# A change to a kernel

A Trainium2 kernel in raw Bass. Each change is traced through the code before it is run; then its result is given, and at the end why.

## The inputs

From the reference program:

~~~python
D_MODEL = 1024
BATCH = 1
SEQ = 256
DEPTH = 2
D_MIX = D_MODEL
HG_HEADS = 4
HG_WIDTH = D_MIX // 4
HG_HEAD_DIM = HG_WIDTH // HG_HEADS
HG_KEY_DIM = 64
HG_CHUNK = 16
LRU_WIDTH = D_MIX // 4
LRU_BLOCKS = 4
LRU_BLOCK_DIM = LRU_WIDTH // LRU_BLOCKS
CONV_WIDTH = 4
LRU_C = 8.0
DA_WIDTH = D_MIX - HG_WIDTH - LRU_WIDTH
DA_HEADS = 4
DA_HEAD_DIM = DA_WIDTH // (2 * DA_HEADS)
Q_BLOCK = 128
D_FF = 3584
N_EXPERTS = 8
TOP_K = 2
N_DENSE = (DEPTH + 1) // 2
N_MOE = DEPTH // 2
DN_ALPHA = (2.0 * DEPTH) ** 0.25
DN_BETA = (8.0 * DEPTH) ** -0.25
EPS = 1e-5
PROJ_SIZES = (HG_HEADS * HG_KEY_DIM, HG_HEADS * HG_KEY_DIM, HG_WIDTH, HG_WIDTH,
              LRU_WIDTH, LRU_WIDTH, DA_WIDTH, DA_WIDTH, DA_WIDTH)
PROJ_SPLITS = tuple(sum(PROJ_SIZES[:i + 1]) for i in range(len(PROJ_SIZES) - 1))
D_PROJ = sum(PROJ_SIZES)
kernel_name = 'hybrid_hgrn2_rglru_diffattn_moe_deepnorm'
~~~

The reference program's inputs, by name, type and shape:

~~~text
x: float32 [1, 256, 1024]
w_in: float32 [2, 1024, 3072]
w_out: float32 [2, 1024, 1024]
hg_lb_logits: float32 [2, 256]
hg_norm_g: float32 [2, 256]
lru_conv_w: float32 [2, 4, 256]
lru_conv_b: float32 [2, 256]
lru_wa: float32 [2, 4, 64, 64]
lru_ba: float32 [2, 256]
lru_wx: float32 [2, 4, 64, 64]
lru_bx: float32 [2, 256]
lru_lambda: float32 [2, 256]
da_lq1: float32 [2, 64]
da_lk1: float32 [2, 64]
da_lq2: float32 [2, 64]
da_lk2: float32 [2, 64]
da_norm_g: float32 [2, 512]
ln1_g: float32 [2, 1024]
ln1_b: float32 [2, 1024]
ln2_g: float32 [2, 1024]
ln2_b: float32 [2, 1024]
ffn_wg: float32 [1, 1024, 3584]
ffn_wu: float32 [1, 1024, 3584]
ffn_wd: float32 [1, 3584, 1024]
router_w: float32 [1, 1024, 8]
moe_wg: float32 [1, 8, 1024, 3584]
moe_wu: float32 [1, 8, 1024, 3584]
moe_wd: float32 [1, 8, 3584, 1024]
~~~

## The kernel

This version passes the check below. Parts that the changes do not touch are left out, as marked.

~~~python
import math
from contextlib import ExitStack
import concourse.bass as bass
from concourse import mybir
P = 128
SLOT_RAW = 3
SLOT_SPLIT = 3
AHEAD = 3
PIECE = 2048
FAR = -3.0e38
def decoder_trunk(nc, x, w_in, w_out, hg_lb_logits, hg_norm_g, lru_conv_w, lru_conv_b, lru_wa, lru_ba,
                  lru_wx, lru_bx, lru_lambda, da_lq1, da_lk1, da_lq2, da_lk2, da_norm_g,
# ... lines 13 to 16 left out
    _, SEQ, D = x.shape
    DEPTH = w_in.shape[0]
# ... lines 19 to 31 left out
    DA_HEADS, DA_DIM, HG_DIM = 4, 64, 64
# ... lines 33 to 50 left out
    C_LB, C_HGN, C_CW, C_CB, C_BA, C_BX, C_LAM, C_DAN, N_VEC = 0, 4, 8, 24, 28, 32, 36, 40, 48
    ctx = ExitStack()
    with ctx:
# ... lines 54 to 71 left out
        ident = sb("ident", [P, P])
        ident_alpha = sb("ident_alpha", [P, P])
        iota_row = sb("iota_row", [P, P])
        before = sb("before", [P, P], bf16)
# ... lines 76 to 84 left out
        vec_rows = sb("vec_rows", [N_VEC, P])
        vec = sb("vec", [P, N_VEC])
# ... lines 87 to 91 left out
        lam_sum = sb("lam_sum", [1, 2 * DEPTH])
        lam_one = sb("lam_one", [1, DEPTH])
        lam_neg = sb("lam_neg", [P, DEPTH])
        lb = sb("lb", [P, DEPTH, 2])
        lb_rest = sb("lb_rest", [P, DEPTH, 2])
        lb_tmp = sb("lb_tmp", [P, 8])
        decay = sb("decay", [P, 2 * DEPTH])
        decay_neg = sb("decay_neg", [P, 2 * DEPTH])
        soft = sb("soft", [P, 4, 2 * DEPTH])
# ... lines 101 to 106 left out
        with ExitStack() as mixer_only:
# ... lines 108 to 121 left out
            logf = mb("logf", [P, 2 * SEQ])
# ... lines 123 to 130 left out
            lam_rows = hv[0:1, :, :].rearrange("p t n -> p (t n)").rearrange("p (k n) -> p k n", k=4)
# ... lines 132 to 134 left out
            lgate, lgelu, lt = shared[:, 1, :], shared[:, 2, :], shared[:, 3, :]
            lr, li, la = run[0], lx[:, :, 3:3 + SEQ], logf
            lt2 = lt.rearrange("p (c t) -> p c t", c=2)
            hgate = logf[:, :].rearrange("p (t n) -> p t n", t=TB)
# ... lines 139 to 197 left out
        bank = [ctx.enter_context(nc.psum_tensor(f"bank{k}", [P, 512], f32)) for k in range(8)]
# ... lines 199 to 204 left out
        vec_in, gate_in, lam_in, norm_in, rw_in, stored = [
            sem(n) for n in "vec_in gate_in lam_in norm_in rw_in stored".split()]
        consts, consts2, lam_taken, vecT_done, vec_done, lam_exp, lam_done, lamB_done, lx_blank = [
            sem(n) for n in "consts consts2 lam_taken vecT_done vec_done lam_exp lam_done lamB_done lx_blank".split()]
# ... lines 209 to 213 left out
        xc_ready, gates_done, act_lru, tanh_done, root_in, root_done, gelu_in, gelu_sig, lru_out, lru_hi = [
            sem(n) for n in ("xc_ready gates_done act_lru tanh_done root_in root_done gelu_in gelu_sig "
# ... lines 216 to 222 left out
        soft_ready, decay_done, var_done, ln_std = [sem(n) for n in "soft_ready decay_done var_done ln_std".split()]
# ... lines 224 to 233 left out
        dve_step, act_step, pool_step = sem("dve_step"), sem("act_step"), sem("pool_step")
# ... lines 235 to 282 left out
        def hid_cols(k):
            return slice(256 * (k // 2) + k % 2, 256 * (k // 2 + 1), 2)
        block = ctx.enter_context(nc.Block())
        @block.sync
        def _(sp):
            def load(c, src, turns=0, reuse=True):
                slot, _, _, n = ring(c, turns)
                if reuse:
                    sp.wait_ge(lo_ready, n - SLOT_RAW + 1)
                dst = raw[slot][:, :].rearrange("p (c n) -> p c n", c=src.shape[1])
                sp.dma_start(dst, src).then_inc(full[slot], 16)
            def load_router():
                sp.dma_start(rw[:, :, :], router_w[0].rearrange("(c p) e -> p c e", p=P)).then_inc(rw_in, 16)
            def load_mixer(l):
                for j in range(NCOL):
                    if l == 0 and j == 0:
                        for t in range(TB):
                            sp.dma_start(xres[:, t, :], x[0, t * P:(t + 1) * P, :]).then_inc(x_in[t], 16)
# ... lines 301 to 306 stand in the diff
                        load_up(MOE0, 0, 0, 0, 0, True, ((j - 5) // 2,))
                for j, q in enumerate(OUT_ORDER):
                    load(MIX0[l] + NCOL + j, out_v[l, q])
            def load_piece(c, i, src, flat=False, first=False):
# ... lines 311 to 313 left out
                if not first or k >= 2 * RING + ONCE:
                    sp.wait_ge(used, c + N_FFN * i - RING + 1)
                elif k >= RING + ONCE:
                    sp.wait_ge(used, c - RING - ONCE + 1)
                elif k >= RING:
                    where, landed = once_w[once_of(c, i)], got_once[once_of(c, i)]
                    if k == RING:
                        sp.wait_ge(used, MIX0[1] + NCOL)
                    elif k == RING + SLOT_SPLIT + 2:
                        sp.wait_ge(mix_lo, 4 * DEPTH)
                    elif k == RING + SLOT_SPLIT + 3:
                        sp.wait_ge(dpv_done, DEPTH)
                    else:
                        sp.wait_ge(used, MOE0 + min(k - RING - 3, 0))
                elif AHEAD <= k < AHEAD + SLOT_RAW:
                    sp.wait_ge(lo_ready, c - AHEAD - SLOT_RAW + 1)
                elif AHEAD + SLOT_RAW <= k < AHEAD + SLOT_RAW + 2:
                    sp.wait_ge(score_done, 3 * DEPTH)
                    sp.wait_ge(mix_lo, 4 * (DEPTH - 1) + 1)
                elif k == AHEAD + SLOT_RAW + 2:
                    sp.wait_ge(wT_done, 3 * DEPTH)
                elif AHEAD + SLOT_RAW + 3 <= k < RING - 1:
                    sp.wait_ge(used, MOE0 + min(k - RING + 3, 0))
                elif k == RING - 1:
                    sp.wait_ge(logit_done, TB)
                dst = where if flat else where.rearrange("p (c n) -> p c n", c=src.shape[1])
                sp.dma_start(dst, src).then_inc(landed, 16)
# ... lines 341 to 369 left out
            with sp.Fori(0, FB) as fb:
# ... lines 371 to 395 left out
            sp.wait_ge(items_done, 1)
            n_first = sp.value_load(item_i[0:1, 0:1], min_val=1, max_val=1 + OVER)
            def expert(col):
                return sp.value_load(item_i[0:1, bass.ds(col + 1, 1)], min_val=0, max_val=E - 1)
# ... lines 400 to 404 left out
            with sp.Fori(0, n_first) as i:
# ... lines 406 to 412 left out
            for q in range(2 * TB):
                sp.wait_ge(x_ready, 2 * TB * (2 * DEPTH - 1) + q + 1)
                cols = slice(q % 2 * 512, (q % 2 + 1) * 512)
                sp.dma_start(out[0, q // 2 * P:(q // 2 + 1) * P, cols], xres[:, q // 2, cols]).then_inc(stored, 16)
            sp.wait_ge(stored, 16 * 2 * TB)
        @block.gpsimd
        def _(pool):
            count = [0]
            def step(ins):
                count[0] += 1
                ins.then_inc(pool_step, 1)
                pool.wait_ge(pool_step, count[0])
# ... lines 425 to 428 left out
            step(pool.memset(ident[:, :], 0.0))
            pool.affine_select(out=ident[:, :], in_=ident[:, :], pattern=[[-1, P]], compare_op=ALU.not_equal,
                               fill=1.0, base=0, channel_multiplier=1).then_inc(consts, 1)
            def load_gates():
                for g, t in ((lru_wa, gate_a), (lru_wx, gate_x)):
                    step(pool.memset(t[:, :, :, :], 0.0))
                    view = g.rearrange("l (c h) i j -> h i (l c) j", h=2)
                    for h in range(2):
                        rows = slice(64 * h, 64 * h + 64)
                        dst = t[rows, :, :, 64 * h:64 * h + 64].rearrange("p l c j -> p (l c) j")
                        pool.dma_start(dst, view[h]).then_inc(gate_in, 16)
            def load_norm(n):
                g, b = ((ln1_g, ln1_b), (ln2_g, ln2_b))[n % 2]
                pool.dma_start(norm_gb[:, 0, :], g[n // 2:n // 2 + 1, :].to_broadcast((P, D))).then_inc(norm_in, 16)
                pool.dma_start(norm_gb[:, 1, :], b[n // 2:n // 2 + 1, :].to_broadcast((P, D))).then_inc(norm_in, 16)
            pool.memset(lx[:, :, 0:3], 0.0).then_inc(lx_blank, 1)
            for n in range(2 * DEPTH):
                if n:
# ... lines 447 to 449 left out
                    load_norm(n)
                    continue
                step(pool.memset(eps[:, :], EPS))
                step(pool.tensor_scalar(ident_alpha[:, :], ident[:, :], ALPHA, None, ALU.mult))
                step(pool.memset(ones[:, :], 1.0))
                step(pool.memset(all_ones[:, :], 1.0))
# ... lines 456 to 462 stand in the diff
                    nb = P // (2 * h)
                    odd = pair_f[:, m, :].rearrange("p (b two h) -> p b two h", two=2, h=h)[:, :, 1, :]
                    step(pool.memset(odd, 1.0))
                    select(odd, [[-2 * h, nb], [0, h]], ALU.is_ge, 0, 1)
# ... lines 467 to 472 left out
                step(pool.iota(tie[:, :], pattern=[[-1, E]], base=E - 1, channel_multiplier=0,
                               allow_small_or_imprecise_dtypes=True))
                step(pool.memset(tie[:, 0:1], 64.0 * SEQ))
                step(pool.memset(before[:, :], 1.0))
# ... lines 477 to 483 stand in the diff
                step(pool.tensor_scalar(soft[:, 2, :], soft[:, 1, :], 1.0 / 19, 1.0 / 17, ALU.mult, ALU.add))
                for k in range(15, 0, -2):
                    step(pool.tensor_tensor(soft[:, 2, :], soft[:, 2, :], soft[:, 1, :], ALU.mult))
                    step(pool.tensor_scalar(soft[:, 2, :], soft[:, 2, :], 1.0 / k, None, ALU.add))
                step(pool.tensor_tensor(soft[:, 2, :], soft[:, 2, :], soft[:, 0, :], ALU.mult))
                step(pool.tensor_scalar(soft[:, 2, :], soft[:, 2, :], -2.0, None, ALU.mult))
                step(pool.tensor_tensor(decay[:, :], soft[:, 2, :], soft[:, 3, :], ALU.add))
                for l in range(DEPTH):
                    lam_init = 0.8 - 0.6 * math.exp(-0.3 * l)
                    step(pool.tensor_scalar(da_g[:, 4 * l:4 * l + 4], vec[:, C_DAN + 4 * l:C_DAN + 4 * l + 4],
# ... lines 494 to 499 stand in the diff
                pe.matmul(o, a[0], b[0], start=first, stop=False, skip_group_check=True)
                pe.matmul(o, a[1], b[0], start=False, stop=False, skip_group_check=True)
                return pe.matmul(o, a[0], b[1], start=False, stop=last, skip_group_check=True)
            def piece(c, width, turns=0):
# ... lines 504 to 506 left out
            def keep_clock(k, times, width=512):
                for _ in range(times):
                    pe.matmul(bank[k][:, 0:width], zeros[:, :], keep[0][:, 0:width] if width > P else zeros[:, :],
                              start=True, stop=True)
# ... lines 511 to 517 left out
            def transpose_x(n):
                for q in range(2 * TB):
                    t, h = q // 2, q % 2
                    if n == 2 and q == TB:
                        keep_clock(3, 7)
# ... lines 523 to 525 left out
                    if n and q == TB + 1:
                        keep_clock(7 if n == 1 else 3, 5)
# ... lines 528 to 532 left out
                    for c in range(4):
                        last = pe.transpose(bank[q][:, c * P:(c + 1) * P],
                                            xres[:, t, (4 * h + c) * P:(4 * h + c + 1) * P], ident[:, :])
# ... lines 536 to 553 left out
            def route_x():
                def turn(q):
                    pe.wait_ge(x_ready, 2 * TB * (2 * DEPTH - 2) + q + 1)
                    for c in range(4):
                        last = pe.transpose(bank[q][:, c * P:(c + 1) * P],
                                            xres[:, q // 2, (4 * (q % 2) + c) * P:(4 * (q % 2) + c + 1) * P], ident[:, :])
# ... lines 560 to 567 left out
                keep_clock(7, 8)
# ... lines 569 to 573 left out
                keep_clock(7, 2)
# ... lines 575 to 578 left out
            def first_projection():
                w = [t[:, :].rearrange("p (c n) -> p c n", n=256) for t in (w_hi[0], w_lo[0])]
                for g in range(2):
                    o, s = bank[0][:, g * 256:(g + 1) * 256], slice(g * P, (g + 1) * P)
# ... lines 583 to 600 left out
            def second_projection():
                pe.wait_ge(hi_ready, 2)
                w = [t[:, :].rearrange("p (c n) -> p c n", n=256) for t in (w_hi[1], w_lo[1])]
                for g in range(2):
                    o, s = bank[1][:, g * 256:(g + 1) * 256], slice(g * P, (g + 1) * P)
# ... lines 606 to 639 left out
            def level(l, m):
# ... lines 641 to 648 left out
                for c in range(2):
                    if m == HG_LEVELS - 1:
                        for h in range(2):
                            r = slice(64 * h, 64 * h + 64)
# ... lines 653 to 655 left out
                    for t in range(TB):
                        q = 2 * t + c
                        s = slice(c * SEQ + t * P, c * SEQ + (t + 1) * P)
                        for h in range(2):
                            r = slice(64 * h, 64 * h + 64)
# ... lines 661 to 668 left out
            def lru_gates(l):
                pe.wait_ge(xc_ready, l + 1)
                pe.wait_ge(gate_in, 64)
                for k, g in enumerate((gate_a, gate_x)):
# ... lines 673 to 675 left out
                last.then_inc(gates_done, 1)
            def scores(l, r):
                if r == 0:
                    pe.wait_ge(taken, NCOL * l + 9)
                    pe.wait_ge(act_lru, l + 1)
                else:
                    pe.wait_ge(score_taken, 3 * l + r)
                for h in range(2 if r < 2 else DA_HEADS):
                    for m in range(2):
                        rows = slice(64 * m, 64 * m + 64)
# ... lines 686 to 734 left out
            def transpose_weights(k, w):
                for h in range(DA_HEADS):
                    last = pe.transpose(bank[k][:, h * P:(h + 1) * P], w[:, h, :], ident[:, :])
                last.then_inc(wT_done, 1)
            pe.wait_ge(consts, 1)
# ... lines 740 to 750 stand in the diff
                        pe.matmul(bank[7][:, 0:DEPTH], ones[0:1, :], lam_one[:, :], start=True,
                                  stop=True).then_inc(lamB_done, 1)
                    if j in (9, 10):
                        scores(l, j - 9)
# ... lines 755 to 770 left out
                for c in range(2):
                    for t in range(TB):
                        last = pe.transpose(bank[4][:, c * SEQ + t * P:c * SEQ + (t + 1) * P],
                                            hout[:, :].rearrange("p (t n) -> p t n", t=TB)[:, t, c * P:(c + 1) * P],
                                            ident[:, :])
# ... lines 776 to 792 left out
                for h in range(DA_HEADS):
                    for t in range(TB):
                        last = pe.transpose(bank[4 + h // 2][:, (h % 2) * SEQ + t * P:(h % 2) * SEQ + (t + 1) * P],
                                            dout[:, t, h * P:(h + 1) * P], ident[:, :])
# ... lines 797 to 848 left out
            keep_clock(7, 5)
# ... lines 850 to 856 left out
            keep_clock(3, 4)
# ... lines 858 to 890 left out
            def turn_full(n, wide=True):
                pe.wait_ge(m_h, n)
                for k in range(8 if wide else 4):
                    last = pe.transpose(bank[6 + k // 4][:, k % 4 * P:(k % 4 + 1) * P], hid[:, hid_cols(k)], ident[:, :])
                last.then_inc(m_T, 1)
            def turn_half(n, wide=True, to=2):
                pe.wait_ge(m_h, n)
                for k in range(4 if wide else 2):
                    last = pe.transpose(bank[to][:, k * P:(k + 1) * P], hid[:, hid_cols(k)], ident[:, :])
# ... lines 900 to 923 left out
            def take_pick(n):
                pe.wait_ge(m_gate, n)
                for t in range(TB):
                    pe.transpose(bank[3][:, t * P:(t + 1) * P], pick[:, t, :], ident[:, :])
# ... lines 928 to 948 left out
            def transpose_gathered_full(n):
                pe.wait_ge(m_xg_tok, n)
                for c in range(DC):
                    last = pe.transpose(bank[6 + c // 4][:, c % 4 * P:(c % 4 + 1) * P],
                                        xg_tok[:, c * P:(c + 1) * P], ident[:, :])
                last.then_inc(m_xgT, 1)
            def transpose_gathered_half(n):
                pe.wait_ge(m_xg_tok, n)
                for c in range(4):
                    last = pe.transpose(bank[7][:, c * P:(c + 1) * P], xg_tok[:, c * P:(c + 1) * P], ident[:, :])
# ... lines 959 to 965 left out
            def scatter_half(g):
                pe.wait_ge(m_y_half, g + 1)
                for t in range(TB):
                    for h in range(2):
                        rows = slice(HALF * h, HALF * h + HALF)
# ... lines 971 to 1013 left out
            def last_half(i, g):
                n = NB * i
                half_first(i)
                for t in range(TB):
                    for h in range(2):
                        pe.matmul(last_bank(t, h)[:, :], ident[:, :], xres[:, t, h * 512:(h + 1) * 512],
# ... lines 1020 to 1030 left out
                for t in range(TB):
                    for h in range(2):
                        rows = slice(HALF * h, HALF * h + HALF)
# ... lines 1034 to 1102 left out
        def _(act):
            count = [0]
            def step(ins):
                count[0] += 1
                ins.then_inc(act_step, 1)
                act.wait_ge(act_step, count[0])
# ... lines 1109 to 1114 left out
            def first_part(h):
                s = slice(h * 1024, (h + 1) * 1024)
                act.wait_ge(full[0] if h else first_in, 16)
                act.activation(w_hi[0][:, s], raw[0][:, s], ACT.Copy).then_inc(hi_ready if h else first_hi, 1)
            def load_vectors():
                rows = [(hg_lb_logits, C_LB, 4), (hg_norm_g, C_HGN, 4), (lru_conv_b, C_CB, 4), (lru_ba, C_BA, 4),
                        (lru_bx, C_BX, 4), (lru_lambda, C_LAM, 4), (da_norm_g, C_DAN, 8)]
                for v, at, n in rows:
# ... lines 1123 to 1130 stand in the diff
                    act.activation(xT_part(0, q), bank[q][:, :].rearrange("p (c t) -> p c t", c=4),
                                   ACT.Copy).then_inc(xT_hi_ready, 1)
            def x_whole_copy(q):
                act.wait_ge(xT_done, 2 * TB * (2 * DEPTH - 1) + q + 1)
                act.activation(x_whole_part(q), bank[q][:, :].rearrange("p (c t) -> p c t", c=4),
                               ACT.Copy).then_inc(x_whole, 1)
            def exps(l, m):
                act.wait_ge(rel_done, 8 * l + m)
                act.activation(rel[m % 2][:, :], rel[m % 2][:, :], ACT.Exp).then_inc(exp_done, 1)
            def norm_std(n, t):
                act.wait_ge(var_done, TB * n + t + 1)
                act.activation(std[:, t:t + 1], mean_var[:, t, 1:2], ACT.Sqrt, bias=eps[:, :]).then_inc(ln_std, 1)
            def softmax(l, r):
                act.wait_ge(max_done, 3 * l + r + 1)
                t, heads = round_heads(r)
                for m in range(2):
                    for h in heads:
                        k = 8 * t + 4 * m + h
                        v = (prob0, prob1)[t][:, m, h, :]
# ... lines 1150 to 1155 stand in the diff
                               bank[(6, 7, 5)[n]][:, :].rearrange("p (g h t) -> p g h t", g=2, h=2),
                               ACT.Copy).then_inc(wT_taken, 1)
            for l in range(DEPTH):
                if l == 0:
                    load_vectors()
                    xT_hi(0)
                    first_part(0)
# ... lines 1163 to 1169 stand in the diff
                    b3 = b[:, :].rearrange("p (t n) -> p t n", t=2)
                    kind = ORDER[j]
                    if kind == HQ:
                        act.activation(hq[:, :], b[:, :], ACT.Copy)
                        done = act.activation(sig[:, :], b[:, :], ACT.Sigmoid)
                    elif kind == HF:
                        act.activation(logf[:, :], b[:, :], ACT.Sigmoid)
                        done = act.activation(hk[:, :], b[:, :], ACT.Sigmoid, scale=-1.0)
                    elif kind == HI:
                        done = act.activation(hv[:, :, :], b3, ACT.Copy)
                    elif kind == HG:
                        act.activation(hgate, b3, ACT.Copy)
                        done = act.activation(hgate_sig, b3, ACT.Sigmoid)
# ... lines 1183 to 1186 left out
                    elif kind == LG:
# ... lines 1188 to 1190 left out
                        done = act.activation(lgelu, b[:, :], ACT.Square)
                    elif kind in (DQ, DQ + 1):
                        h = 2 * (kind - DQ)
                        done = act.activation(dq[:, h:h + 2, :], b3, ACT.Copy)
                    elif kind in (DK, DK + 1):
                        h = 2 * (kind - DK)
                        done = act.activation(dk[:, h:h + 2, :], b3, ACT.Copy)
# ... lines 1198 to 1208 stand in the diff
                    if j == 2:
                        exps(l, 1)
# ... lines 1211 to 1236 stand in the diff
                    if j == 8:
                        act.wait_ge(lru_out, l + 1)
                        act.activation(mixT_hi[:, 2 * SEQ:4 * SEQ], lr[:, :], ACT.Copy).then_inc(lru_hi, 1)
                    if j >= 10:
# ... lines 1241 to 1247 left out
                act.activation(head_r[:, :], head_ms[:, :], ACT.Sqrt, bias=eps[:, :],
                               scale=1.0 / HG_DIM).then_inc(hstd_done, 1)
# ... lines 1250 to 1253 left out
                for c in range(2):
                    last = act.activation(mixT_hi[:, c * SEQ:(c + 1) * SEQ], bank[4][:, c * SEQ:(c + 1) * SEQ],
                                          ACT.Copy, scale=vec[:, C_HGN + 2 * l + c:C_HGN + 2 * l + c + 1])
# ... lines 1257 to 1265 left out
                act.activation(head_r[:, :], head_r[:, :], ACT.Sqrt, bias=eps[:, :],
                               scale=1.0 / (2 * DA_DIM)).then_inc(dstd_done, 1)
                act.wait_ge(dT_done, l + 1)
                for h in range(DA_HEADS):
                    last = act.activation(mixT_hi[:, (4 + h) * SEQ:(5 + h) * SEQ],
                                          bank[4 + h // 2][:, (h % 2) * SEQ:(h % 2 + 1) * SEQ], ACT.Copy,
                                          scale=da_g[:, 4 * l + h:4 * l + h + 1])
# ... lines 1273 to 1312 left out
            act.activation(gates[:, 0, :], gates[:, 3, :], ACT.Exp).then_inc(gap_exp, 1)
# ... lines 1314 to 1356 left out
            def output_full(n, done):
                act.wait_ge(used, done)
                act.wait_ge(m_slot, n)
                for k in range(2):
                    act.activation(y_tok[:, k * 512:(k + 1) * 512], bank[4 + k][:, :], ACT.Copy,
                                   scale=gate_slot[:, :]).then_inc(m_y_full, 1)
            def output_half(n, done):
                act.wait_ge(used, done)
                act.wait_ge(m_slot, n)
                act.activation(y_tok[:, 0:512], bank[4][:, :], ACT.Copy, scale=gate_slot[:, :]).then_inc(m_y_half, 1)
# ... lines 1367 to 1457 left out
            act.activation(y_tok[:, 0:512], bank[4][:, :], ACT.Copy, scale=gate_slot[:, :]).then_inc(m_y_half, 1)
# ... lines 1459 to 1461 left out
        def _(dve):
            count = [0]
            def step(ins):
                count[0] += 1
                ins.then_inc(dve_step, 1)
                dve.wait_ge(dve_step, count[0])
            def lo(c, turns=0):
                slot, k, _, n = ring(c, turns)
                dve.wait_ge(hi_ready, n + 1)
                dve.tensor_tensor(w_lo[k][:, :], raw[slot][:, :], w_hi[k][:, :].bitcast(f32),
                                  ALU.subtract).then_inc(lo_ready, 1)
            def mark(ins):
                count[0] += 1
                ins.then_inc(dve_step, 1)
                return count[0]
# ... lines 1477 to 1485 left out
            def norm_half(t, h, sums):
                return mark(dve.bn_stats(stats[:, t, h, :], sums(t, h)[:, :]))
            def norm_mean(t, last):
                dve.wait_ge(dve_step, last)
                dve.bn_aggr(mean_var[:, t, :], stats[:, t, :, :].rearrange("p a b -> p (a b)")).then_inc(var_done, 1)
            def norm_apply(n, t, sums):
                dve.wait_ge(norm_in, 32 * (n + 1))
                dve.wait_ge(var_done, TB * n + t + 1)
                for h in range(2):
                    made = mark(dve.scalar_tensor_tensor(half(t, h), sums(t, h)[:, :], mean_var[:, t, 0:1],
                                                         norm_gb[:, 0, h * 512:(h + 1) * 512], ALU.subtract, ALU.mult))
                    if h == 0:
                        dve.wait_ge(ln_std, TB * n + t + 1)
                        made = mark(dve.reciprocal(rstd[:, t:t + 1], std[:, t:t + 1]))
                    dve.wait_ge(dve_step, made)
                    dve.scalar_tensor_tensor(half(t, h), half(t, h), rstd[:, t:t + 1],
                                             norm_gb[:, 1, h * 512:(h + 1) * 512], ALU.mult,
                                             ALU.add).then_inc(x_ready, 1)
# ... lines 1504 to 1534 left out
            def take_level(l, m):
                dve.wait_ge(level_done, HG_LEVELS * l + m + 1)
                w = 1 << max(m - 1, 0)
                for h in range(2):
# ... lines 1539 to 1543 left out
                    if m == 0:
                        mask = ident[:, :].unsqueeze(1).to_broadcast((P, 4, P))
# ... lines 1546 to 1562 left out
            def masked_scores(l, r):
# ... lines 1564 to 1568 left out
                for m in range(2):
                    s = bank[6 + m][:, :].rearrange("p (h k) -> p h k", k=width)
                    last = dve.tensor_tensor(p[:, m, :, :], s, mask, ALU.add)
# ... lines 1572 to 1576 left out
            def weights(l, r):
# ... lines 1578 to 1585 left out
                for h in heads:
                    last = dve.scalar_tensor_tensor(p[:, 0, h, :], p[:, 1, h, :], ratio[:, 4 * t + h:4 * t + h + 1],
                                                    p[:, 0, h, :], ALU.mult, ALU.add)
# ... lines 1589 to 1595 left out
            v = vec[:, C_LAM:C_LAM + 2 * DEPTH]
            def parameters():
                dve.wait_ge(vecT_done, 1)
                step(dve.tensor_copy(vec[:, :], bank[7][:, 0:N_VEC]))
                step(dve.tensor_scalar(soft[:, 1, :], v, -1.0, None, ALU.mult))
                step(dve.tensor_tensor(soft[:, 0, :], v, soft[:, 1, :], ALU.min))
                l0, l1 = vec[:, C_LB:C_LB + 2], vec[:, C_LB + 2:C_LB + 4]
                step(dve.tensor_tensor(lb_tmp[:, 4:6], l0, l1, ALU.max))
                step(dve.tensor_tensor(lb_tmp[:, 0:2], l0, lb_tmp[:, 4:6], ALU.subtract))
                step(dve.tensor_tensor(lb_tmp[:, 2:4], l1, lb_tmp[:, 4:6], ALU.subtract))
                dve.wait_ge(lam_in, 64)
                pairs = lam_rows[:, :, :].rearrange("p (m k) n -> p m k n", k=2)
# ... lines 1608 to 1621 stand in the diff
                                                    lam_sum[:, DEPTH + k:DEPTH + k + 1], ALU.add, ALU.subtract)
                last.then_inc(lam_done, 1)
                step(dve.tensor_scalar(soft[:, 1, :], soft[:, 0, :], 2.0, None, ALU.add))
                step(dve.tensor_scalar(soft[:, 3, :], v, 0.0, None, ALU.min))
                dve.reciprocal(soft[:, 1, :], soft[:, 1, :]).then_inc(soft_ready, 1)
            for l in range(DEPTH):
                m0 = MIX0[l]
                if l == 0:
                    xT_lo(0)
                    for h in range(2):
                        part = slice(h * 1024, (h + 1) * 1024)
# ... lines 1633 to 1653 stand in the diff
                dve.wait_ge(logf_done, l + 1)
                if l == 0:
                    dve.wait_ge(consts2, 1)
                for n in range(3):
                    step(dve.tensor_tensor_scan(run[n][:, :], keep[n][:, :], logf[:, :], 0.0, ALU.mult, ALU.add))
# ... lines 1659 to 1662 left out
                for j in range(4):
                    made = []
                    for c in range(2):
                        w = vec[:, C_CW + 8 * l + 2 * j + c:C_CW + 8 * l + 2 * j + c + 1]
                        src = lx[:, c, j:j + SEQ]
                        if j == 0:
                            b = vec[:, C_CB + 2 * l + c:C_CB + 2 * l + c + 1]
                            last = mark(dve.tensor_scalar(xc[:, c, :], src, w, b, ALU.mult, ALU.add))
                        else:
                            dve.wait_ge(dve_step, conv_step[c])
                            last = mark(dve.scalar_tensor_tensor(xc[:, c, :], src, w, xc[:, c, :], ALU.mult, ALU.add))
                        made.append(last)
                    conv_step = made
                dve.wait_ge(dve_step, last)
                dve.sem_inc(xc_ready, 1)
                for m in range(1, HG_LEVELS):
# ... lines 1679 to 1685 left out
                    lo(m0 + 4 + m)
                    if m == 1:
                        dve.wait_ge(taken, NCOL * l + 4)
                        c1 = 2.0 * math.sqrt(2.0 / math.pi)
                        step(dve.tensor_scalar(lgelu, lgelu, c1 * 0.044715, c1, ALU.mult, ALU.add))
                        dve.tensor_tensor(lgelu, lgelu, lgate, ALU.mult).then_inc(gelu_in, 1)
                    if m == 3:
                        dve.wait_ge(tanh_done, l + 1)
                        dve.wait_ge(gelu_sig, l + 1)
                        step(dve.tensor_tensor(lgate, lgate, lgelu, ALU.mult))
                        step(dve.tensor_tensor(lgelu, la[:, :], la[:, :], ALU.mult))
                        dve.scalar_tensor_tensor(lt, lgelu, 1.0, lt, ALU.add, ALU.mult).then_inc(root_in, 1)
                    if m == 4:
                        step(dve.tensor_tensor(li, li, xc, ALU.mult))
                    if m == 5:
                        dve.wait_ge(root_done, l + 1)
                        step(dve.tensor_tensor(li, li, lt2, ALU.mult))
                    if m in (5, 6):
                        s = slice((m - 5) * SEQ, (m - 4) * SEQ)
                        scanned = mark(dve.tensor_tensor_scan(lr[:, s], la[:, s], li[:, m - 5, :], 0.0, ALU.mult, ALU.add))
                    if m == 6:
                        dve.wait_ge(dve_step, scanned)
                        dve.tensor_tensor(lr[:, :], lr[:, :], lgate, ALU.mult).then_inc(lru_out, 1)
                    if m == 7:
                        dve.wait_ge(lru_hi, l + 1)
                        s = slice(2 * SEQ, 4 * SEQ)
                        dve.tensor_tensor(mixT_lo[:, s], lr[:, :], mixT_hi[:, s].bitcast(f32),
# ... lines 1713 to 1719 left out
                lo(m0 + 13)
# ... lines 1721 to 1737 left out
                for c in range(2):
                    s = slice(c * SEQ, (c + 1) * SEQ)
                    g = vec[:, C_HGN + 2 * l + c:C_HGN + 2 * l + c + 1]
# ... lines 1741 to 1743 left out
                lo(m0 + 14)
# ... lines 1745 to 1751 left out
                lo(m0 + 15)
                for h in range(DA_HEADS):
                    if h % 2 == 0:
                        dve.wait_ge(dT_hi_ready, 2 * l + h // 2 + 1)
                    s = slice((4 + h) * SEQ, (5 + h) * SEQ)
# ... lines 1757 to 1761 left out
                if l == 0:
                    lo(DENSE0)
                residual_norm(2 * l, 0, m0 + N_MIX)
# ... lines 1765 to 1767 left out
                lo(DENSE0 + 1)
                def hidden(fb, h):
# ... lines 1770 to 1772 left out
                    s = slice(h * 512, (h + 1) * 512)
                    dve.tensor_tensor(mixT_lo[:, s], hid2[h], mixT_hi[:, s].bitcast(f32),
                                      ALU.subtract).then_inc(d_lo, 1)
                def blocks(fb):
                    for k in range(2, 5):
                        lo(DENSE0 + k, fb)
                    hidden(fb, 0)
                    lo(DENSE0 + 5, fb)
                    hidden(fb, 1)
                    lo(DENSE0 + 6, fb)
                with dve.Fori(0, FB - 1) as fb:
                    blocks(fb)
                    lo(DENSE0 + 7, fb)
# ... lines 1786 to 1788 left out
                lo(DENSE0 + 7, FB - 1)
            dve.wait_ge(xT_done, 4 * TB * DEPTH)
            dve.tensor_copy(x_whole_part(3), bank[3][:, :].rearrange("p (c t) -> p c t", c=4)).then_inc(x_whole_end, 1)
            for t in range(TB):
# ... lines 1793 to 1795 left out
                last = mark(dve.max_index(best_at[:, t, :], best[:, t, :], logit[:, t, :]))
            dve.wait_ge(dve_step, last)
            step(dve.tensor_copy(best_f[:, :, :], best_at[:, :, :]))
            for k in range(TOP_K):
                last = mark(dve.tensor_tensor(hot[:, k, :, :], iota_row[:, 0:E].unsqueeze(1).to_broadcast((P, TB, E)),
                                              best_f[:, :, k:k + 1].to_broadcast((P, TB, E)), ALU.is_equal))
            dve.wait_ge(dve_step, last)
            dve.tensor_tensor(routed[:, :, :], hot[:, 0, :, :], hot[:, 1, :, :], ALU.add).then_inc(routed_done, 1)
# ... lines 1804 to 1812 left out
            step(dve.scalar_tensor_tensor(place[:, :, :], rank, 1.0, routed[:, :, :], ALU.add, ALU.mult))
            step(dve.tensor_scalar(slot_at[:, :, 0:1], place[:, :, 0:1], -1.0, None, ALU.add))
            choose_rows(slice(0, 1), iota_half[:, :])
            mark(dve.tensor_copy(count_sb[:, :], bank[4][:, 2 * E:3 * E]))
            dve.wait_ge(gap_exp, 1)
            step(dve.tensor_scalar(gates[:, 1, :], gates[:, 0, :], 1.0, None, ALU.add))
            step(dve.reciprocal(gates[:, 1, :], gates[:, 1, :]))
            step(dve.tensor_tensor(gates[:, 2, :], gates[:, 0, :], gates[:, 1, :], ALU.mult))
            for t in range(TB):
                last = mark(dve.tensor_scalar(combine[:, t, :], hot[:, 0, t, :], gates[:, 1, t:t + 1], None, ALU.mult))
            dve.wait_ge(dve_step, last)
            for t in range(TB):
                last = mark(dve.scalar_tensor_tensor(combine[:, t, :], hot[:, 1, t, :], gates[:, 2, t:t + 1],
                                                     combine[:, t, :], ALU.mult, ALU.add))
            dve.wait_ge(dve_step, last)
            step(dve.tensor_copy(slot_gate[:, :, 0:1], combine[:, :, 0:1]))
            choose_gates(slice(0, 1))
            def order_experts():
                step(dve.scalar_tensor_tensor(size_key[:, :], count_sb[:, :], float(E), tie[:, :], ALU.mult, ALU.add))
# ... lines 1832 to 1834 left out
                mark(dve.tensor_copy(cap[:, 0:1], order[:, 0:1]))
                step(dve.tensor_scalar(cap[:, 1:E], order[:, 1:E], HEAVY + 0.5, float(HALF), ALU.is_lt, ALU.mult))
                mark(dve.tensor_scalar(low[:, :], order[:, :], HEAVY + 0.5, None, ALU.is_lt))
                step(dve.tensor_scalar(cap[:, :], cap[:, :], float(HALF), None, ALU.add))
                step(dve.tensor_tensor(excess[:, :], count_sb[:, :], cap[:, :], ALU.subtract))
                step(dve.tensor_scalar(over[:, 0, :], excess[:, :], 0.5, None, ALU.is_gt))
                for k in (1, 2):
                    step(dve.scalar_tensor_tensor(over[:, 0, :], excess[:, :], HALF * k + 0.5, over[:, 0, :],
                                                  ALU.is_gt, ALU.add))
            def order_overflow():
                mark(dve.scalar_tensor_tensor(mid[:, :], order[:, :], HEAVY + 2.5, low[:, :], ALU.is_lt, ALU.subtract))
                mark(dve.tensor_scalar(at_col[:, 0, :], order[:, :], float(OVER), None, ALU.add))
                step(dve.tensor_tensor_scan(over[:, 1, :], ones[:, 0:E], over[:, 0, :], 0.0, ALU.mult, ALU.add))
                mark(dve.tensor_scalar(n_over[:, :], over[:, 1, E - 1:E], -OVER - 3.0, None, ALU.add))
                a = mark(dve.tensor_scalar(item_f[:, 0:1], over[:, 1, E - 1:E], 1.0, None, ALU.add))
                mark(dve.scalar_tensor_tensor(at_col[:, 0, :], low[:, :], 2.0, at_col[:, 0, :], ALU.mult, ALU.add))
                step(dve.tensor_tensor(start[:, :], over[:, 1, :], over[:, 0, :], ALU.subtract))
                step(dve.scalar_tensor_tensor(at_col[:, 0, :], mid[:, :], n_over[:, 0:1], at_col[:, 0, :],
                                              ALU.mult, ALU.add))
                mark(dve.tensor_copy(at_col[:, 0, 0:1], order[:, 0:1]))
                step(dve.scalar_tensor_tensor(base[:, :], start[:, :], -float(HALF), cap[:, :], ALU.mult, ALU.add))
                step(dve.tensor_scalar(base[:, :], base[:, :], -float(HALF), None, ALU.add))
                shape = (P, COLS, E)
                cols = iota_row[:, 0:COLS].unsqueeze(2).to_broadcast(shape)
                mark(dve.tensor_tensor(sel[:, 0, :, :], cols, at_col[:, 0, :].unsqueeze(1).to_broadcast(shape),
                                       ALU.is_equal))
                mark(dve.tensor_tensor(sel[:, 1, :, :], cols, start[:, :].unsqueeze(1).to_broadcast(shape), ALU.is_gt))
                step(dve.tensor_tensor(sel[:, 2, :, :], cols, over[:, 1, :].unsqueeze(1).to_broadcast(shape),
                                       ALU.is_gt))
                mark(dve.scalar_tensor_tensor(sel_off[:, :, :], cols, float(HALF),
                                              base[:, :].unsqueeze(1).to_broadcast(shape), ALU.mult, ALU.add))
# ... lines 1866 to 1868 left out
                dve.wait_ge(dve_step, a)
# ... lines 1870 to 1875 left out
            def order_slots():
# ... lines 1877 to 1880 left out
                dve.wait_ge(dve_step, b)
# ... lines 1882 to 1924 left out
            def accumulate(i, full):
                for q in range(2 * TB):
# ... lines 1927 to 1929 left out
                    dve.tensor_tensor(half(t, h), half(t, h), bank[4 + 2 * t + h][:, :], ALU.add).then_inc(m_acc, 1)
# ... lines 1931 to 2042 left out
~~~

## The check

Each version is built for the chip and then run in the instruction-level simulator with its race detector on. The run must end, and the outputs must be finite and agree with the reference within bounds. A version can fail by a data race, a semaphore race, a deadlock, NaN or inf, wrong values, a read of memory that it has not written, or a refusal by the build. The simulator fills memory that was never written with NaN and refuses most reads of bytes that still belong to an earlier tile.

## Change 1, to the kernel above

~~~diff
--- before.py
+++ after.py
@@ -301,6 +301,8 @@
                         for h in range(2):
                             dst = raw[0][:, h * 1024:(h + 1) * 1024].rearrange("p (c n) -> p c n", c=4)
                             sp.dma_start(dst, in_v[0, ORDER[0], :, 4 * h:4 * h + 4, :]).then_inc(full[0] if h else first_in, 16)
+                        for k, v in enumerate((da_lq1, da_lk1, da_lq2, da_lk2)):
+                            sp.dma_start(lam_rows[:, k, :], v.rearrange("(a l) d -> a (l d)", a=1)).then_inc(lam_in, 16)
                         continue
                     load(MIX0[l] + j, in_v[l, ORDER[j]], reuse=MIX0[l] + j >= SLOT_RAW)
                     if l and j in (5, 7, 9):
@@ -456,7 +458,6 @@
                 for m, width in enumerate((16, 64, 256)):
                     step(pool.memset(keep[m][:, :], 1.0))
                     step(pool.memset(keep[m][:, :].rearrange("p (b w) -> p b w", w=width)[:, :, 0:1], 0.0))
-                load_gates()
                 step(pool.memset(pair_f[:, :, :], 0.0))
                 for m in range(7):
                     h = 1 << m
@@ -477,7 +478,7 @@
                 select(before[:, :], [[1, P]], ALU.is_gt, 0, -1)
                 pool.iota(iota_row[:, :], pattern=[[1, P]], base=0, channel_multiplier=0,
                           allow_small_or_imprecise_dtypes=True).then_inc(consts2, 1)
-                load_norm(0)
+                load_gates()
                 pool.wait_ge(soft_ready, 1)
                 step(pool.tensor_tensor(soft[:, 0, :], soft[:, 0, :], soft[:, 1, :], ALU.mult))
                 step(pool.tensor_tensor(soft[:, 1, :], soft[:, 0, :], soft[:, 0, :], ALU.mult))
@@ -494,6 +495,7 @@
                                             1.0 - lam_init, None, ALU.mult))
                 step(pool.tensor_scalar(decay_neg[:, :], decay[:, :], -8.0, None, ALU.mult))
                 pool.tensor_scalar(decay[:, :], decay[:, :], 8.0, None, ALU.mult).then_inc(decay_done, 1)
+                load_norm(0)
         @block.tensor
         def _(pe):
             def product(o, a, b, first, last):
@@ -740,11 +742,12 @@
             keep_clock(7, 26, P)
             for l in range(DEPTH):
                 transpose_x(2 * l)
+                if l == 0:
+                    pe.wait_ge(vec_in, 16 * 8)
+                    pe.transpose(bank[7][:, 0:N_VEC], vec_rows[:, :], ident[0:N_VEC, 0:N_VEC]).then_inc(vecT_done, 1)
+                    keep_clock(6, 24, P)
                 for j in range(NCOL):
                     project(l, j)
-                    if j == 0 and l == 0:
-                        pe.wait_ge(vec_in, 16 * 8)
-                        pe.transpose(bank[7][:, 0:N_VEC], vec_rows[:, :], ident[0:N_VEC, 0:N_VEC]).then_inc(vecT_done, 1)
                     if j == 3 and l == 0:
                         pe.wait_ge(consts2, 1)
                         pe.wait_ge(lam_done, 1)
@@ -1123,8 +1126,6 @@
                     act.dma_start(vec_rows[at:at + n, :], v.rearrange("l (c p) -> (l c) p", p=P)).then_inc(vec_in, 16)
                 act.dma_start(vec_rows[C_CW:C_CW + 16, :],
                               lru_conv_w.rearrange("l j (c p) -> (l j c) p", p=P)).then_inc(vec_in, 16)
-                for k, v in enumerate((da_lq1, da_lk1, da_lq2, da_lk2)):
-                    act.dma_start(lam_rows[:, k, :], v.rearrange("(a l) d -> a (l d)", a=1)).then_inc(lam_in, 16)
             def xT_hi(n, parts=range(2 * TB)):
                 for q in parts:
                     act.wait_ge(xT_done, 2 * TB * n + q + 1)
@@ -1150,6 +1151,26 @@
                         last = act.activation(v, v, ACT.Exp, bias=row_max[:, k:k + 1], scale=DA_DIM ** -0.5,
                                               accum_out=row_sum[:, k:k + 1])
                 last.then_inc(prob_done, 1)
+            def recurrent_gates(l):
+                act.wait_ge(gates_done, l + 1)
+                for c in range(2):
+                    s = slice(c * SEQ, (c + 1) * SEQ)
+                    act.activation(lr[:, s], bank[6][:, s], ACT.Sigmoid,
+                                   bias=vec[:, C_BA + 2 * l + c:C_BA + 2 * l + c + 1])
+                    last = act.activation(li[:, c, :], bank[7][:, s], ACT.Sigmoid,
+                                          bias=vec[:, C_BX + 2 * l + c:C_BX + 2 * l + c + 1])
+                last.then_inc(act_lru, 1)
+                act.wait_ge(act_lru, l + 1)
+                act.wait_ge(gelu_in, l + 1)
+                act.wait_ge(decay_done, 1)
+                act.activation(lgelu, lgelu, ACT.Sigmoid).then_inc(gelu_sig, 1)
+                for c in range(2):
+                    s = slice(c * SEQ, (c + 1) * SEQ)
+                    act.activation(lt[:, s], lr[:, s], ACT.Tanh,
+                                   scale=decay_neg[:, 2 * l + c:2 * l + c + 1])
+                    last = act.activation(la[:, s], lr[:, s], ACT.Exp,
+                                          scale=decay[:, 2 * l + c:2 * l + c + 1])
+                last.then_inc(tanh_done, 1)
             def take_weights(l, n):
                 act.wait_ge(wT_done, 3 * l + n + 1)
                 act.activation(pairT[:, :, (1, 2, 0)[n], :, :],
@@ -1163,7 +1184,14 @@
                     first_part(1)
                 for c in range(2 if l else 1, 3):
                     hi(MIX0[l] + c)
+                    if l == 0 and c == 1:
+                        act.wait_ge(vec_done, 1)
+                        act.activation(soft[:, 0, :], soft[:, 0, :], ACT.Exp)
+                        act.activation(lb_tmp[:, 0:4], lb_tmp[:, 0:4], ACT.Exp)
+                        act.activation(lam_sum[:, :], lam_sum[:, :], ACT.Exp).then_inc(lam_exp, 1)
                 for j in range(NCOL):
+                    if j == 5:
+                        recurrent_gates(l)
                     hi(MIX0[l] + j + 3)
                     act.wait_ge(used, MIX0[l] + j + 1)
                     b = bank[j % 4]
@@ -1198,11 +1226,6 @@
                     else:
                         done = act.activation(dv[kind - DV], b3, ACT.Copy)
                     done.then_inc(taken, 1)
-                    if j == 1 and l == 0:
-                        act.wait_ge(vec_done, 1)
-                        act.activation(soft[:, 0, :], soft[:, 0, :], ACT.Exp)
-                        act.activation(lb_tmp[:, 0:4], lb_tmp[:, 0:4], ACT.Exp)
-                        act.activation(lam_sum[:, :], lam_sum[:, :], ACT.Exp).then_inc(lam_exp, 1)
                     if j == 1:
                         act.wait_ge(f_ready, l + 1)
                         act.activation(logf[:, :], logf[:, :], ACT.Ln).then_inc(logf_done, 1)
@@ -1211,26 +1234,6 @@
                         exps(l, 2)
                     if 3 <= j <= 8:
                         exps(l, j)
-                    if j == 5:
-                        act.wait_ge(gates_done, l + 1)
-                        for c in range(2):
-                            s = slice(c * SEQ, (c + 1) * SEQ)
-                            act.activation(lr[:, s], bank[6][:, s], ACT.Sigmoid,
-                                           bias=vec[:, C_BA + 2 * l + c:C_BA + 2 * l + c + 1])
-                            last = act.activation(li[:, c, :], bank[7][:, s], ACT.Sigmoid,
-                                                  bias=vec[:, C_BX + 2 * l + c:C_BX + 2 * l + c + 1])
-                        last.then_inc(act_lru, 1)
-                        act.wait_ge(act_lru, l + 1)
-                        act.wait_ge(gelu_in, l + 1)
-                        act.wait_ge(decay_done, 1)
-                        act.activation(lgelu, lgelu, ACT.Sigmoid).then_inc(gelu_sig, 1)
-                        for c in range(2):
-                            s = slice(c * SEQ, (c + 1) * SEQ)
-                            act.activation(lt[:, s], lr[:, s], ACT.Tanh,
-                                           scale=decay_neg[:, 2 * l + c:2 * l + c + 1])
-                            last = act.activation(la[:, s], lr[:, s], ACT.Exp,
-                                                  scale=decay[:, 2 * l + c:2 * l + c + 1])
-                        last.then_inc(tanh_done, 1)
                     if j == 7:
                         act.wait_ge(root_in, l + 1)
                         act.activation(lt, lt, ACT.Sqrt).then_inc(root_done, 1)
@@ -1608,14 +1611,12 @@
                 step(dve.tensor_tensor(lam_prod[:, :, :], pairs[:, :, 0, :], pairs[:, :, 1, :], ALU.mult))
                 dve.reduce_sum(lam_sum[:, :], lam_prod[:, :, :].rearrange("p m (l d) -> p (m l) d", d=DA_DIM),
                                axis=AX).then_inc(vec_done, 1)
-                lo(3)
-                lo(4)
+                lo(1)
                 dve.wait_ge(lam_exp, 1)
                 step(dve.tensor_tensor(lb_tmp[:, 4:6], lb_tmp[:, 0:2], lb_tmp[:, 2:4], ALU.add))
                 step(dve.reciprocal(lb_tmp[:, 4:6], lb_tmp[:, 4:6]))
-                step(dve.memset(lb[:, 0, :], 0.0))
                 step(dve.tensor_tensor(lb[:, 1, :], lb_tmp[:, 2:4], lb_tmp[:, 4:6], ALU.mult))
-                step(dve.tensor_scalar(lb_rest[:, :, :], lb[:, :, :], -1.0, 1.0, ALU.mult, ALU.add))
+                dve.tensor_scalar(lb_rest[:, 1, :], lb[:, 1, :], -1.0, 1.0, ALU.mult, ALU.add)
                 for k in range(DEPTH):
                     lam_init = 0.8 - 0.6 * math.exp(-0.3 * k)
                     last = dve.scalar_tensor_tensor(lam_one[:, k:k + 1], lam_sum[:, k:k + 1], lam_init,
@@ -1633,21 +1634,17 @@
                         dve.wait_ge(hi_ready if h else first_hi, 1)
                         dve.tensor_tensor(w_lo[0][:, part], raw[0][:, part], w_hi[0][:, part].bitcast(f32),
                                           ALU.subtract).then_inc(lo_ready if h else first_lo, 1)
-                for c in range(2 if l else 1, 3):
+                if l == 0:
+                    parameters()
+                for c in range(2, 5):
                     lo(m0 + c)
-                if l:
-                    lo(m0 + 3)
-                    lo(m0 + 4)
-                else:
-                    parameters()
                 dve.wait_ge(taken, NCOL * l + 2)
-                for c in range(2):
+                for c in range(2 if l else 0):
                     s = slice(c * SEQ, (c + 1) * SEQ)
-                    last = mark(dve.tensor_scalar(logf[:, s], logf[:, s], lb_rest[:, l, c:c + 1], lb[:, l, c:c + 1],
-                                                  ALU.mult, ALU.add))
-                dve.wait_ge(dve_step, last)
+                    step(dve.tensor_scalar(logf[:, s], logf[:, s], lb_rest[:, l, c:c + 1], lb[:, l, c:c + 1],
+                                           ALU.mult, ALU.add))
                 dve.tensor_scalar(logf[:, :], logf[:, :], 2.0 ** -63, None, ALU.max).then_inc(f_ready, 1)
-                for c in range(2):
+                for c in range(2 if l else 0):
                     s = slice(c * SEQ, (c + 1) * SEQ)
                     dve.tensor_scalar(hk[:, s], hk[:, s], lb_rest[:, l, c:c + 1], None, ALU.mult)
                 dve.tensor_tensor(hq[:, :], hq[:, :], sig[:, :], ALU.mult).then_inc(qk_ready, 1)
~~~

### Trace

1. The hunks in order.
 - sp: four `lam_rows` DMAs (bytes of `hv`, `lam_in` +64) move here.
 - pool: `load_gates()` moves after `consts2`, and `load_norm(0)` after `decay_done`.
 - pe: the `vec_rows` transpose into bank 7 goes ahead of `project(0,0)`. A new `keep_clock(6, 24, P)` writes bank 6.
 - act: its `lam_rows` DMAs go. The gate block becomes `recurrent_gates(l)`, run before `hi(8)` at j == 5 instead of after `exps(l, 5)`. The three start-up Exps go after `hi(1)`.
 - dve: `parameters()` runs before lo(1..4) and holds `lo(1)`. `lb[:, 0, :]` is no longer set, only `lb_rest[:, 1, :]` is made, and layer 0 skips the scaling of `logf` and `hk`.

2. Lambda loads. The added loop stands beside `for h in range(2)` under l == 0, j == 0, so it runs once: 4 × 16 = 64, matching `dve.wait_ge(lam_in, 64)`. The target is a [1, 128] slice, the same shape as before. Can ACT's later write `done = act.activation(hv[:, :, :], b3, ACT.Copy)` overtake the DVE read? ACT waits for `vec_done`, raised by the reduction after `lam_prod`, before any column. Ordered.

3. Start-up cycle on layer 0.
 - ACT issues 7 + 1 vector DMAs first, so PE's `pe.wait_ge(vec_in, 16 * 8)` is met without PE.
 - `transpose_x(0)` needs only the xres loads and `ident`.
 - PE raises `vecT_done`. DVE, after both halves of `w_lo[0]` (from `first_part(0)` and `(1)`), enters `parameters()` and raises `vec_done`.
 - ACT has done `hi(1)` by then, so hi_ready = 2. It passes `vec_done` and raises `lam_exp`.
 - DVE's `lo(1)` wants hi_ready 2, already there. Then `lam_exp` is met.
 No cycle.

4. Next trips. `lo(2)` takes hi(2), issued after the Exps. `lo(3)` takes hi(3) at ACT j = 0 and `lo(4)` takes hi(4) at j = 1, both before the second `taken`, which DVE awaits afterwards. The raw ring holds three: load(3) waits lo_ready 1 (second half of column 0), and load(4) waits 2, raised by `lo(1)` before the `lam_exp` wait. `project(0,0)` needs only column 0; `project(0,1)` needs `lo(1)`. These advance.

5. Operands of the moved Exps. `soft[:, 0, :]` and `lb_tmp[:, 0:4]` are written through `step`, and `lam_sum` by the instruction raising `vec_done`. DVE and pool read the results behind `lam_exp` and `soft_ready`. No unordered read.

6. PSUM. Bank 7 receives vecT, then DVE's copy. PE's next printed write there waits `lam_done`, which DVE raises after that copy. Bank 6's new dummy writes read `zeros`, as the preceding `keep_clock(7, 26, P)` does. The other printed uses of bank 6, `lru_gates` (read by ACT after `gates_done`) and the scores, come later in PE's program, and matmuls complete in program order by the Trainium skill's TensorE page. No reader coincides with the dummies.

7. Pool. `load_gates()` gives 2 × 2 × 16 = 64 for `pe.wait_ge(gate_in, 64)`, and stands before the `soft_ready` wait, so it depends on nothing from DVE. `load_norm(0)` adds 32 to `norm_in` after `decay_done`, still ahead of iteration n = 1. `norm_apply(0)` wants exactly 32, and pool's path to it depends on `soft_ready`, which step 3 reaches.

8. Lower bound. Is `lb[:, 0, :]` or `lb_rest[:, 0, :]` still read? Both printed loops run `range(2 if l else 0)`, so only index 1 is used. For layer 0 the old factors were 1 and 0, an identity, so values stay. The unstepped `lb_rest[:, 1, :]` write is followed by stepped DVE work (`soft[:, 1, :]`) long before layer 1, and the VectorE queue is strict FIFO. At l = 0 `hk` comes straight from ACT; DVE waits `taken` 2 before raising `qk_ready`, so PE sees it. At l = 1 each `logf` scaling is stepped before the max.

9. Does `recurrent_gates` at the head of j == 5 deadlock? ACT has then made hi up to 7, taken five columns and run exps up to 4.
 - DVE must reach m == 1 for `gelu_in`: `lo(m0 + 5)` (hi(5) at j = 2) and `taken` 4 are met. `xc_ready` is raised before this loop.
 - The PE call site of `lru_gates` is left out. Bound it from the passing version: there DVE stops at m == 3 on `tanh_done`, after lo(7), until the gates finish. So nothing PE does before `lru_gates` could need lo(8), meaning at most project(7).
 - project(7) needs hi(7), made at j = 4, and bank 3, taken at j = 3. Both exist now.
 - Level work: could PE need exps(5) first? The old order permitted that only if level 5 ran ahead of DVE's iteration-4 work. The level banks and waits are left out, so this is not fully closed.

10. `exps(l, 4)` precedes the gates and wants rel_done 8l + 4. The old code ran `exps(l, 5)` before `tanh_done`, so DVE already produced rel 5 before its m == 3 stall; rel 4 is available too.

11. Aliases: `lr` is `run[0]`, `li` is part of `lx`, `la` is `logf`. The convolution's reads of `lx` and the scans' reads of `logf` precede `xc_ready`, and ACT waits `gates_done`, which follows it. Does DVE still read `run[0]` for rel 5 while ACT writes `lr`? The old place stood behind rel_done 5, the new behind rel_done 4. With `w = 1 << max(m - 1, 0)`, level 4 spans 2w = 16 and level 5 spans 32. Scan widths are 16, 64, 256, so spans up to 16 fit `run[0]` and level 5 naturally takes `run[1]`. The selecting line is left out; the widths favour safety.

12. Dropped waits and later users. `act_lru`, `gelu_in`, `decay_done` all move with the block, and `tanh_done`, `gelu_sig` are still raised once per layer. `root_done` at j == 7 and `lru_hi` at j == 8 follow it. Layer 1 repeats with l + 1 thresholds.

13. Weighing: no printed line fails. The riskiest new access is ACT's earlier write of `run[0]`, closed by `act.wait_ge(rel_done, 8 * l + m)` at m = 4 if level 5 reads the wider scan. The residual risks are that race and a hidden level wait. A pass is forecast.

Verdict before the run: it passes the check (chance of passing: 82 in 100).

### Result

The version passed the check. It also gave the right result on a Trainium2 chip.

## Why change 1 passed

A near version failed with a data race:

~~~text
RaceCondition: Single-core race (core 0)
READ(keep0) without proper synchronization with prior op WRITE(keep0) which is Pool instruction #14, but this READ is only synchronized with Pool instructions through #8.
Prior Instruction I-2663 :  PL Memset wait:S[pool_step]>=6 out=[dt.bfloat16@keep0_set:[[512, 128], [1, 512]]] mode=Const constant=16256  update:S[pool_step]++1
Current Instruction I-2865 :  PE Matmult out=[dt.float32@bank6_set:[[512, 128], [1, 512]]] in=[dt.bfloat16@keep0_set:[[512, 128], [1, 512]], dt.bfloat16@zeros_set:[[128, 128], [1, 128]]] start_tensor_calc=True stop_tensor_calc=True tile_size=(128, 128) tile_position=(0, 0) 
~~~

From that version to this one:

~~~diff
--- before.py
+++ after.py
@@ -459,5 +459,4 @@
                     step(pool.memset(keep[m][:, :], 1.0))
                     step(pool.memset(keep[m][:, :].rearrange("p (b w) -> p b w", w=width)[:, :, 0:1], 0.0))
-                load_gates()
                 step(pool.memset(pair_f[:, :, :], 0.0))
                 for m in range(7):
@@ -480,5 +479,5 @@
                 pool.iota(iota_row[:, :], pattern=[[1, P]], base=0, channel_multiplier=0,
                           allow_small_or_imprecise_dtypes=True).then_inc(consts2, 1)
-                load_norm(0)
+                load_gates()
                 pool.wait_ge(soft_ready, 1)
                 step(pool.tensor_tensor(soft[:, 0, :], soft[:, 0, :], soft[:, 1, :], ALU.mult))
@@ -497,4 +496,5 @@
                 step(pool.tensor_scalar(decay_neg[:, :], decay[:, :], -8.0, None, ALU.mult))
                 pool.tensor_scalar(decay[:, :], decay[:, :], 8.0, None, ALU.mult).then_inc(decay_done, 1)
+                load_norm(0)
         @block.tensor
         def _(pe):
@@ -746,5 +746,5 @@
                     pe.wait_ge(vec_in, 16 * 8)
                     pe.transpose(bank[7][:, 0:N_VEC], vec_rows[:, :], ident[0:N_VEC, 0:N_VEC]).then_inc(vecT_done, 1)
-                    keep_clock(6, 6)
+                    keep_clock(6, 24, P)
                 for j in range(NCOL):
                     project(l, j)
~~~

The place most easily broken is the clock-holding call that the change adds on PE before `project(0, 0)`. `keep_clock` chooses its moving operand by width: `keep[0][:, 0:width] if width > P else zeros[:, :]`. With `keep_clock(6, 24, P)` the width is 128, which is not above `P`, so both operands are `zeros` and no byte of `keep[0]` is read.

The near version wrote `keep_clock(6, 6)`, taking the default width of 512. The message shows the consequence: the PE matmul I-2865 writes `bank6` and reads `keep0` as [1, 512], with `zeros` as the other operand. The earlier write is the Pool memset I-2663, Pool instruction #14, while PE is synchronized with Pool only through #8. At that point PE has passed the printed `pe.wait_ge(consts, 1)`, and `consts` is raised before the `keep` memsets. The printed PE wait for `consts2`, raised after them, comes only at j == 3.

The rule comes from the code and the message: a PE read of Pool-written bytes needs a wait covering that write. The Trainium skill also states that the engines run independently and synchronize only through semaphores. The other wait-sensitive moves, of `recurrent_gates` and of `parameters()`, passed the run. The near version on a chip: not run.

The trace in hindsight. The forecast was right. Step 6 decided the near version's risk: "Bank 6's new dummy writes read `zeros`", which is true for width `P`, though the width test in `keep_clock` was not quoted. Step 6's list of the other printed uses of bank 6 is incomplete: `take_weights`, `turn_full` and `transpose_gathered_full`, among others, name it too, and they also come later. The counts of 64 for `lam_in` and `gate_in`, 32 for `norm_in`, and the spans 16 and 32 hold on recount.

Step 13 ranked the earlier write of `run[0]` as riskiest. Step 9 rested on the left-out level waits and step 11 on a guess from widths, as they said; steps 3 and 4 also leaned on left-out lines of `transpose_x` and `ring`. The pass settles these in the simulator, for the schedule it checked; the separate chip run gave the right result.

To carry over. When filler matmuls are added or moved earlier, check which buffer the chosen width makes them read, and whether a wait already passed on PE covers that buffer's writer on Pool.
